# A change to a kernel

A Trainium2 kernel in raw Bass. Each change is traced through the code before it is run; then its result is given, and at the end why.

## The inputs

From the reference program:

~~~python
D_MODEL = 1024
BATCH = 1
SEQ = 1024
DEPTH = 2
DEC_BATCH = 8
DEC_SEQ = 1
PAST_LEN = 2048
PAGE_SIZE = 128
N_AB = (DEPTH + 1) // 2
N_C = DEPTH // 2
D_A = D_MODEL // 2
DK_A = 128
H_A = D_A // DK_A
DV_A = D_A // H_A
CHUNK_A = 64
D_B = D_MODEL // 2
HD_B = 64
H_B = D_B // HD_B
N_KV_B = 2
REP_B = H_B // N_KV_B
CMP_BLOCK = 32
CMP_STRIDE = 16
CMP_HIDDEN = 2 * HD_B
SEL_BLOCK = 64
N_SEL = 16
N_LOCAL = 2
WINDOW = 512
WIN_BLOCK = 128
QB_SEL = 64
D_C = D_MODEL
CHUNK_C = 128
G_C = 8
GC_DIM = D_C // G_C
D_FF = 4 * D_MODEL
A_COLS = 4 * D_A
KV_COLS = 2 * N_KV_B * HD_B
B_COLS = D_B + 3 * KV_COLS + 3 * H_B
AB_COLS = A_COLS + B_COLS
ATT_SCALE = HD_B ** -0.5
EPS = 1e-6
BIG = 1e6
kernel_name = "hgrn2_nsa_gmlp_hybrid_step"
_drawn_inputs = setup_inputs
def setup_inputs(seed: int = 0) -> dict:
    key = jax.random.key(seed)
    ks = jax.random.split(key, 32)
    nrm = lambda k, shape, scale: jax.random.normal(k, shape, jnp.float32) * scale
    n_pages = PAST_LEN // PAGE_SIZE
    n_pool = (DEC_BATCH * n_pages * 5) // 4
    w_buf = min(WINDOW, PAST_LEN)
    page_table = jax.random.permutation(ks[0], n_pool)[:DEC_BATCH * n_pages].reshape(DEC_BATCH, n_pages).astype(jnp.int32)
    return {
        "x_prompt": nrm(ks[1], (BATCH, SEQ, D_MODEL), 1.0),
        "x_sample": nrm(ks[2], (DEC_BATCH, DEC_SEQ, D_MODEL), 1.0),
        "cache_cmp_kv": nrm(ks[3], (N_AB, n_pool, PAGE_SIZE, 2, N_KV_B, HD_B), 1.0),
        "cache_sel_kv": nrm(ks[4], (N_AB, n_pool, PAGE_SIZE, 2, N_KV_B, HD_B), 1.0),
        "state_win_kv": nrm(ks[5], (N_AB, DEC_BATCH, w_buf, 2, N_KV_B, HD_B), 1.0),
        "state_hgrn": nrm(ks[6], (N_AB, DEC_BATCH, H_A, DK_A, DV_A), 0.5),
        "page_table": page_table,
        "norm_mix": 1.0 + nrm(ks[7], (DEPTH, D_MODEL), 0.1),
        "norm_ffn": 1.0 + nrm(ks[8], (DEPTH, D_MODEL), 0.1),
        "norm_final": 1.0 + nrm(ks[9], (D_MODEL,), 0.1),
        "w_in_ab": nrm(ks[10], (N_AB, D_MODEL, AB_COLS), D_MODEL ** -0.5),
        "w_out_ab": nrm(ks[11], (N_AB, D_A + D_B, D_MODEL), (D_A + D_B) ** -0.5),
        "hgrn_lower_bounds": nrm(ks[12], (N_AB, D_A), 0.5),
        "hgrn_norm": 1.0 + nrm(ks[13], (N_AB, DV_A), 0.1),
        "cmp_pe": nrm(ks[14], (N_AB, 2, CMP_BLOCK, HD_B), 0.1),
        "cmp_w1": nrm(ks[15], (N_AB, 2, CMP_BLOCK * HD_B, CMP_HIDDEN), (CMP_BLOCK * HD_B) ** -0.5),
        "cmp_w2": nrm(ks[16], (N_AB, 2, CMP_HIDDEN, HD_B), CMP_HIDDEN ** -0.5),
        "w_in_c": nrm(ks[17], (N_C, D_MODEL, 2 * D_C), D_MODEL ** -0.5),
        "ln_c_g": 1.0 + nrm(ks[18], (N_C, D_C), 0.1),
        "ln_c_b": nrm(ks[19], (N_C, D_C), 0.1),
        "w_s": nrm(ks[20], (N_C, G_C, CHUNK_C, CHUNK_C), CHUNK_C ** -0.5),
        "b_s": 1.0 + nrm(ks[21], (N_C, G_C, CHUNK_C), 0.1),
        "w_out_c": nrm(ks[22], (N_C, D_C, D_MODEL), D_C ** -0.5),
        "w_ffn1": nrm(ks[23], (DEPTH, D_MODEL, D_FF), D_MODEL ** -0.5),
        "w_ffn2": nrm(ks[24], (DEPTH, D_FF, D_MODEL), D_FF ** -0.5),
    }
def setup_inputs(seed=0):
    import zlib
    import numpy as np
    out = dict(_drawn_inputs(seed))
    spreads = {}
    factors = {}
    for name, (base, spread) in spreads.items():
        noise = np.random.default_rng([zlib.crc32(name.encode()), seed]).standard_normal(out[name].shape)
        drawn = base * np.exp(spread * noise) if base else spread * noise
        out[name] = __import__('jax').numpy.asarray(drawn.astype(out[name].dtype))
    for name, factor in factors.items():
        out[name] = (out[name] * factor).astype(out[name].dtype)
    return out
~~~

## The kernel

This version passes the check below. Parts that the changes do not touch are left out, as marked.

~~~python
from contextlib import ExitStack
import concourse.bass as bass
from concourse import mybir
F32 = mybir.dt.float32
F32R = mybir.dt.float32r
BF16 = mybir.dt.bfloat16
I32 = mybir.dt.int32
U8 = mybir.dt.uint8
ALU = mybir.AluOpType
ACT = mybir.ActivationFunctionType
AX = mybir.AxisListType
P = 128
D = 1024
SEQ = 1024
NB = 8
T = SEQ + NB
TC = T // 3
KT = D // P
NT = SEQ // P
NH = 4
HB = 8
PAST = 2048
WIN = 512
NCMP_P = 63
NCMP_S = 127
# ... lines 26 to 28 left out
UNIT = 1024
def build(nc, x_prompt, x_sample, cache_cmp, cache_sel, state_win, state_hgrn, page_table,
# ... lines 31 to 35 left out
    with ctx:
        A = KT * T * 4
        base = (nc.sbuf_base + 31) // 32 * 32
        R_H = base
        R_X = R_H + A
        R_W = R_X + 2 * A
        R_G = R_W + 2 * 4 * UNIT + 4 * 8 * UNIT
        R_C = R_G + 2 * A
        def at(name, off, shape, dt=F32):
            return nc.alloc_sbuf_tensor_at(name, shape, dt, offset=off)
        cpos = [R_C]
        def const(name, shape, dt=F32):
# ... lines 48 to 57 left out
        psum = ctx.enter_context(nc.psum_tensor("psum", [P, 8, 512], F32))
# ... lines 59 to 137 left out
        def link(eng, ins):
            s, k = (dve_c, "dve") if eng == "dve" else (act_c, "act")
            chain[k] += 1
            ins.then_inc(s, 1)
            return s, chain[k]
# ... lines 143 to 155 left out
        def sp_units(sp, first, sources, rows=8):
# ... lines 157 to 204 left out
        def t_product(pe, slot, bset, rhs, k0, kn, stride, c0, inc, tiles=None, release=None):
# ... lines 206 to 217 left out
        def t_product_pair(pe, slot, rhs, inc, tiles, inside, freed=None):
# ... lines 219 to 425 left out
        def act_ffn(act, layer, first):
            g0 = layer * FFG
            with act.Fori(0, FFG) as g:
                for j in range(4):
                    act.wait_ge(unit_done, g * 8 + (first + j + 1))
# ... lines 431 to 446 left out
        def dve_ffn(dve, layer, first, behind=None):
# ... lines 448 to 450 left out
            def group(g, behind, thirdwise=False):
                for j in range(4):
# ... lines 453 to 455 left out
                    dve.tensor_tensor(alo[:, j, :], frel[:, j % 2, :], ahi[:, j, :].bitcast(F32),
                                      ALU.subtract).then_inc(f_act, 1)
                for n in range(8):
                    if n % 2 == 0:
                        dve.wait_ge(part_done, g * 4 + (part_base[layer] + n // 2 + 1))
                    else:
                        dve.wait_ge(unit_done, g * 8 + (first + 4 + n // 2 + 1))
# ... lines 463 to 492 left out
        def sp_gmlp(sp):
# ... lines 494 to 497 left out
            sp.dma_start(lng[:, :], ln_c_g[0:1, :].to_broadcast([P, D])).then_inc(c_in, 16)
            sp.dma_start(lnb[:, :], ln_c_b[0:1, :].to_broadcast([P, D])).then_inc(c_in, 16)
# ... lines 500 to 569 left out
        def act_gmlp(act):
# ... lines 571 to 589 left out
            for k in range(KT):
                act.wait_ge(c_us, k + 1)
                act.activation(uT[:, k, :], uT[:, k, :], ACT.Gelu_apprx_tanh).then_inc(c_u, 1)
                if k == 0:
                    act.wait_ge(c_st, 9)
                    act.activation(vagg[:, :, 2], vagg[:, :, 1], ACT.Sqrt, bias=epsc[:, 0:1]).then_inc(c_sd, 1)
            for g in range(8):
                act.wait_ge(c_y, g + 1)
                act.activation(xhi[:, g, :], uT[:, g, :], ACT.Copy).then_inc(c_hi, 1)
        def dve_gmlp(dve):
# ... lines 600 to 608 left out
            for t in range(NT + 1):
                m = P if t < NT else NB
                src = vC[:, t, :] if t < NT else vCs[:, :]
# ... lines 612 to 624 left out
            for t in range(NT + 1):
                m = P if t < NT else NB
                src = vC[:, t, :] if t < NT else vCs[:, :]
# ... lines 628 to 632 left out
                dve.tensor_tensor(src, src, lnb[0:m, :], ALU.add).then_inc(c_vn, 1)
# ... lines 634 to 661 left out
        H = NH * T * 4
        qT = at("qT", R_G, [P, NH, T])
        fT = at("fT", R_G + H, [P, NH, T])
        gT = at("gT", R_G + 2 * H, [P, NH, T])
        qB = at("qB", R_G + 3 * H, [P, NH, T])
# ... lines 667 to 672 left out
        wg_raw = at("wg_raw", R_H + 28512, [P, KT, 24])
        wgs = at("wgs", R_H + 29280, [P, KT, 56], F32R)
# ... lines 675 to 680 stand in the diff
        att = at("att", R_H + 19296, [P, 4 * NT, 64])
        hS = at("hS", R_H + 19296, [P, 2, NH, P])
# ... lines 683 to 689 left out
        umask = at("umask", R_G + A + 12 * T, [P, 8, P])
        LEVELS = 7
        a_ps = sem("ab_scaled")
# ... lines 693 to 704 left out
        V_PAIR = {0: 0, 4: 256}
        AB_END = phases["ab_n"] + 10
        def sp_ab(sp):
# ... lines 708 to 714 left out
                             hT[:, 2 * x:2 * x + 2, :].rearrange("p k t -> p (k t)")).then_inc(s_spill, 16)
            sp_units(sp, phases["ab_t"] + 8, units[8:])
# ... lines 717 to 724 stand in the diff
                sp.wait_ge(a_v, 9 * (x + 2))
                cols = slice(256 * x, 256 * x + 256)
                sp.dma_start(kvs[0:SEQ, cols].rearrange("(i p) c -> p i c", p=P), kvst[:, :, :]).then_inc(a_st, 16)
                sp.dma_start(kvs[SEQ:T, cols], kvst_s[:, :]).then_inc(a_st, 16)
                dst = prompt[x][0, 0].rearrange("(i p) a g d -> p i (a g d)", p=P)
                sp.dma_start(dst, kvst[:, :, :] if x < 2 else kvst[:, 4:8, :]).then_inc(a_st, 16)
                if x < 2:
                    dst = sample[x][0].rearrange("b t a g d -> (b t) (a g d)")
                else:
                    dst = win_sample[0, :, WIN - 1].rearrange("b a g d -> b (a g d)")
                sp.dma_start(dst, kvst_s[:, :]).then_inc(a_st, 16)
        def pe_ab(pe):
            first = phases["ab_t"]
            assert first == 0
# ... lines 739 to 742 left out
            for u in range(2, 16):
                pe.wait_ge(w_ready, u + 1)
                pe.wait_ge(a_ps, u - 1)
                t_product(pe, u % 4, u % 2, (xhi, xlo), 0, KT, P, 0, unit_done)
            pe.wait_ge(a_wgs, 4)
            pe.wait_ge(a_ps, 15)
# ... lines 749 to 754 left out
            for pair in range(5):
# ... lines 756 to 759 left out
                for t in range(NT + 1):
# ... lines 761 to 763 left out
                    if n == 3:
                        pe.wait_ge(a_ps, 16)
# ... lines 766 to 775 left out
        def act_ab(act):
            act_spread(act, 0, qB[:, NH - 1, :])
            act.wait_ge(s_lb0, 1)
            act.activation(lbound[:, 0, :], lbound[:, 1, :], ACT.Exp).then_inc(s_lb, 1)
            for u in range(12):
                kind, j = u // 4, u % 4
                x = (qT, gT, fT)[kind][:, j, :]
                act.wait_ge(a_ps, u + 1)
# ... lines 784 to 789 stand in the diff
                act.activation(gates[0:m, t, :], psum[0:m, 6, 24 * t:24 * t + 24], ACT.Sigmoid,
                               scale=rstd[0:m, 2, t:t + 1]).then_inc(a_gs, 1)
        def dve_gate_weights(dve):
            dve.wait_ge(a_wg, 16)
            link("dve", dve.memset(fold[:, :], 0.0))
            dve.tensor_copy(wgs[:, :, 24:32], zeroc[:, 0:1].unsqueeze(2).to_broadcast([P, KT, 8])).then_inc(a_wgs, 1)
# ... lines 796 to 799 left out
            dve.tensor_tensor(wgs[:, :, 32:56], wg_raw[:, :, :], wgs[:, :, 0:24].bitcast(F32), ALU.subtract)\
# ... lines 801 to 810 left out
        def dve_ab(dve):
            small_lb = small[:, 5 * KT + 1:5 * KT + 1 + NH]
            dve.tensor_tensor(lbound[:, 1, :], small_lb, small_lb, ALU.subtract).then_inc(s_lb0, 1)
            dve.wait_ge(n_R, 1)
            for u in range(16):
                kind, j = u // 4, u % 4
                dve.wait_ge(unit_done, u + 1)
                dst = thirds((qT, gT, fT, qB)[kind][:, j, :])
                r = thirds(qB[:, NH - 1, :])
                if kind < 3:
                    dve.tensor_tensor(dst, pset(u % 2), r, ALU.mult).then_inc(a_ps, 1)
                else:
                    dve.scalar_tensor_tensor(dst, pset(u % 2), 0.125, r, ALU.mult, ALU.mult).then_inc(a_ps, 1)
# ... lines 824 to 834 left out
            for pair in range(5):
                u = phases["ab_n"] + 2 * pair
                for t in range(NT + 1):
# ... lines 838 to 840 left out
                    src = psum[0:(P if t < NT else NB), n % 6, 0:256]
                    if t < NT:
                        dve.wait_ge(part_done, 8 * pair + t + 1)
                        dst = vH[:, t, V_PAIR[pair]:V_PAIR[pair] + 256] if pair in V_PAIR else kvst[:, t, :]
                    else:
                        dve.wait_ge(unit_done, u + 2)
                        dst = vHs[:, V_PAIR[pair]:V_PAIR[pair] + 256] if pair in V_PAIR else kvst_s[:, :]
                    m = P if t < NT else NB
                    dve.tensor_scalar(dst, src, rstd[0:m, 2, t:t + 1], None, ALU.mult).then_inc(a_v, 1)
# ... lines 850 to 860 left out
        g_S = sem("state_updated")
# ... lines 862 to 873 left out
        g_sS = sem("sample_states_updated")
# ... lines 875 to 897 left out
        def dve_masks(dve):
            dve.wait_ge(s_lm, LM_POOL)
            for b in range(2):
                r = slice(64 * b, 64 * b + 64)
                dve.tensor_copy(diag[r, :], ident[r, r]).then_inc(s_lm, 1)
                dve.tensor_copy(lmask[r, 1, :], umask[r, 0, r]).then_inc(s_lm, 1)
                for l in range(2, LEVELS):
# ... lines 905 to 910 stand in the diff
        prow = at("prow", R_W + 16384, [P, NT, 4, P])
        kcT_s = at("kcT_s", R_W + 32768, [P, NB, NCMP_S])
        vcs = at("vcs", R_W + 36864, [P, NB, P])
        hid = at("hid", R_H + 29536, [P, 2, 2, 128])
# ... lines 915 to 918 left out
        kcTp = const("kcTp", [P, 2, NCMP_P])
        vcp = const("vcp", [P, 2, 64])
        hbias = const("hbias", [P, 2])
        pt = const("pt", [P, P], I32)
# ... lines 923 to 927 left out
        m_kn = sem("new_rows_landed")
# ... lines 929 to 931 left out
        m_rows = [sem("rows_landed0"), sem("rows_landed1")]
        m_rowp = sem("prompt_rows_landed")
        m_pr = sem("rows_permuted")
        m_T = sem("rows_transposed")
        m_xp = sem("row_pairs_ready")
        m_h = sem("cmp_hidden_product")
        m_hg = sem("cmp_hidden_ready")
# ... lines 939 to 944 left out
        q_mv = sem("prompt_queries_moved")
# ... lines 946 to 949 left out
        GROUPS_BEFORE = [sum(job_tiles(x) for x in range(c)) for c in range(NB + 2)]
        def half_groups(x):
            c, k = divmod(x, 2)
            n = job_tiles(c) // 2
            first = GROUPS_BEFORE[c] + k * n
            return [(first + r, r // 2, r % 2) for r in range(n)]
        JOINED = 6
# ... lines 957 to 964 stand in the diff
            for gi, h, g in half_groups(x)[part]:
                dve.wait_ge(m_xp, gi + 1)
                lo, hi = (0, 31) if h == 0 else (31, 63)
                dve.tensor_tensor(diff[:, :, g, lo:hi], even[:, :, g, lo + 1:hi + 1], odd[:, :, g, lo:hi], ALU.subtract)\
                    .then_inc(m_df, 1)
                dve.wait_ge(m_df, MADE_ONCE + 2 * (gi - half_groups(JOINED)[0][0]) + 1)
                m = slice(32 * h, 32 * h + 32)
                dve.tensor_tensor(even[:, :, g, m], even[:, :, g, m], odd[:, :, g, m], ALU.subtract).then_inc(m_df, 1)
        def pool_index(pool):
# ... lines 974 to 977 left out
            pool.affine_select(out=cmpmask[:, :, :], in_=cmpmask[:, :, :], compare_op=ALU.is_ge, fill=NEG,
                               base=-31, pattern=[[P, NT], [-16, NCMP_P]], channel_multiplier=1)\
                .then_inc(m_cm, 1)
        def dve_index(dve):
            dve.wait_ge(m_pt, 16)
            dve.wait_ge(m_io, 1)
            v = pt[:, :].rearrange("p (n q) -> p n q", q=4)
# ... lines 985 to 987 left out
        def dve_iota(dve):
            dve.wait_ge(m_io, 1)
            for q in range(4):
# ... lines 991 to 1004 stand in the diff
                pool.indirect_dma_start(out=dst[:, i, :], out_offset=None, in_=view,
                                        in_offset=bass.IndirectOffsetOnAxis(ap=idx[:, b * 4 + i:b * 4 + i + 1], axis=0))\
                    .then_inc(sem_, 16)
        def pool_mid(pool):
            def low(c):
                pool.wait_ge(g_hi, c + 1)
                t = slice(c * P, (c + 1) * P) if c < NT else slice(SEQ, T)
                pool.tensor_tensor(xlo[:, 0:NH, t], gT[:, :, t], xhi[:, 0:NH, t].bitcast(F32), ALU.subtract)\
# ... lines 1013 to 1016 left out
            hv = hatt[:, :, 0:SEQ].rearrange("p h (c t) -> p c h t", t=P)
            pool.memset(hv[:, :, :, 0:64], 0.0).then_inc(g_z, 1)
            pool.wait_ge(q_mv, 16)
            pool.wait_ge(m_w, 48)
            for k in range(2):
                pool.memset(xp[k][:, 2, :, :, 63:64], 0.0).then_inc(m_df, 1)
                pool.tensor_tensor(wab[k][:, :, :], w1c[:, k, 0:8, :], w1c[:, k, 8:16, :], ALU.add).then_inc(m_df, 1)
            for c in range(NT + 1):
                low(c)
        def dve_cmp_outputs(dve, c):
            dve.wait_ge(m_o, c + 1)
            if c == 0:
                dve.tensor_copy(kcTp[:, :, :].rearrange("p g n -> p (g n)"), psum[:, 4, 0:2 * NCMP_P]).then_inc(m_oe, 1)
                dve.tensor_copy(vcp[0:NCMP_P, :, :].rearrange("p g d -> p (g d)"), psum[0:NCMP_P, 4, P:2 * P])\
                    .then_inc(m_oe, 1)
            else:
                dve.tensor_copy(kcT_s[:, c - 1, :], psum[:, 4, 0:NCMP_S]).then_inc(m_oe, 1)
                dve.tensor_copy(vcs[0:NCMP_S, c - 1, :], psum[0:NCMP_S, 4, P:2 * P]).then_inc(m_oe, 1)
        def dve_mid(dve):
            def place(l, j):
                n = 4 * l + j
                dve.wait_ge(g_mm, n + 1)
                src = psum[:, 5 + n % 2, :].rearrange("p (x t) -> p x t", x=8)
                dst = att[:, 8 * j:8 * j + 8, :]
# ... lines 1041 to 1046 left out
            def update(l, a):
# ... lines 1048 to 1053 left out
                shape = [P, NH, 256 // m, m]
# ... lines 1055 to 1063 left out
            def sample_state(b):
                dve.wait_ge(g_sv, b + 1)
                dve.wait_ge(g_sp, b + 1)
                for h in range(NH):
                    last = dve.scalar_tensor_tensor(hSs[:, b, h, :], psum[:, 7, h * P:(h + 1) * P],
                                                    kE[:, h, SEQ + b:SEQ + b + 1], hSs[:, b, h, :],
# ... lines 1070 to 1072 left out
                last.then_inc(g_sS, 1)
            def permute(c, half):
                dve.wait_ge(m_rows[half], 128 * c)
                dve.wait_ge(m_T, half_groups(2 * c - 1)[min(2 * half + 1, job_tiles(c - 1) // 2 - 1)][0] + 1)
                for e in range(2):
                    ins = dve.tensor_copy(
                        prow[:, 4 * half:4 * half + 4, :, :].rearrange("p m a (e d) -> p m a e d", e=2)[:, :, :, e, :],
                        rows[:, half, :, 256 * e:256 * e + 256].rearrange("p m (a d) -> p m a d", a=4))
                    if e == 0:
                        link("dve", ins)
# ... lines 1083 to 1089 stand in the diff
                both = psum[:, 2 + k, 256:384].rearrange("p (g m) -> p g m", g=2)[:, :, 0:n]
                s, v = link("dve", dve.tensor_copy(p2s[:, :, 0:n], both))
                dve.wait_ge(s, v)
                for z in range(2):
                    own_ = psum[:, 2 + k, 128 * z:128 * z + 128].rearrange("p (g m) -> p g m", g=2)[:, :, 0:n]
                    dst = hid[:, k, :, :].rearrange("p g (m z) -> p z g m", z=2)[:, z, :, 0:min(n, 64)]
                    ins = dve.tensor_tensor(dst, own_, p2s[:, :, 0:n], ALU.add)
# ... lines 1097 to 1099 left out
            def state(c):
                dve.wait_ge(g_kv, c + 1)
                src = psum[:, 6, :].rearrange("p (h e) -> p h e", h=NH)
                if c == 0:
                    dve.tensor_copy(hS[:, 0, :, :], src).then_inc(g_S, 1)
                    return
                dve.wait_ge(g_S, c)
# ... lines 1107 to 1112 left out
                last.then_inc(g_S, 1)
# ... lines 1114 to 1118 left out
            def normed(c):
# ... lines 1120 to 1123 left out
                dve.tensor_tensor(on[:, :, :], psum[:, 7, :].rearrange("p (h e) -> p h e", h=NH),
                                  hss[:, 2, :].unsqueeze(2).to_broadcast([P, NH, P]), ALU.mult).then_inc(g_on, 1)
# ... lines 1126 to 1157 left out
            dve.scalar_tensor_tensor(gT[:, :, SEQ:T], oss[:, 0, :].rearrange("p (h b) -> p h b", h=NH), hgain,
                                     gT[:, :, SEQ:T], ALU.mult, ALU.mult).then_inc(g_ys, 1)
# ... lines 1160 to 1180 left out
            joined(14)
            permute(NB, 1)
            differences(dve, 16)
            dve_cmp_outputs(dve, 6)
            joined(15)
            dve_keys(dve)
# ... lines 1187 to 1194 stand in the diff
            def pairs(x, part=slice(0, 4)):
                c, k = divmod(x, 2)
                for gi, half, g in half_groups(x)[part]:
# ... lines 1198 to 1224 stand in the diff
                    act.wait_ge(g_kv, c)
                act.activation(kbT[:, :, :].rearrange("p h t -> p (h t)"), psum[:, 5, :], ACT.Copy).then_inc(g_kev, 1)
            def high(c):
                act.wait_ge(g_y, c + 1)
                t = slice(c * P, (c + 1) * P)
                act.activation(xhi[:, 0:NH, t], gT[:, :, t], ACT.Copy).then_inc(g_hi, 1)
            def permute(c, half):
                if c == 0:
                    act.wait_ge(m_rowp, 32)
                else:
                    act.wait_ge(m_rows[half], 128 * c)
# ... lines 1236 to 1242 left out
                ins.then_inc(m_pr, 1)
            def decayed(b):
                for h in range(NH):
                    ins = act.activation(hSs[:, b, h, :], hSs[:, b, h, :], ACT.Copy, scale=fT[:, h, SEQ + b:SEQ + b + 1])
# ... lines 1247 to 1250 left out
            act.dma_start(w1c[:, :, :, :], cmp_w1[0].rearrange("k (j p) h -> p k j h", p=P)).then_inc(m_w, 16)
            act.dma_start(hSs[:, :, :, :], state_hgrn[0].rearrange("b h d e -> d b h e")).then_inc(g_sin, 16)
            permute(0, 0)
            act.wait_ge(q_mv, 16)
            pairs(0)
# ... lines 1256 to 1263 stand in the diff
            for b in range(3):
                decayed(b)
            for l in range(2, LEVELS):
                x = l - 2
                if l == 6:
                    act.wait_ge(g_sS, NB)
                    act.dma_start(hgrn_sample[0].rearrange("b h d e -> d b h e"), hSs[:, :, :, :]).then_inc(g_sst, 16)
                    act.wait_ge(g_so, 1)
                    link("act", act.activation(oss[:, 0, :], psum[:, 7, 0:NH * NB], ACT.Copy))
                    act.activation(oss[:, 1, :], psum[:, 7, 0:NH * NB], ACT.Square).then_inc(g_ssq, 1)
                pairs(x + 1)
                if l == 6:
# ... lines 1276 to 1279 left out
                    act.activation(hv[64:P, :, :, 64:P], av[64:P, :, :, :], ACT.Copy).then_inc(g_ha, 1)
                    act.activation(hv[0:64, :, :, 0:64], av[0:64, :, :, :], ACT.Copy).then_inc(g_ha, 1)
# ... lines 1282 to 1304 left out
            for c in range(NT):
# ... lines 1306 to 1310 left out
                act.activation(hss[:, 1, :], hss[:, 0, :], ACT.Sqrt, bias=epsc[:, 0:1], scale=1.0 / P).then_inc(g_std, 1)
# ... lines 1312 to 1318 left out
            high(NT - 1)
            act.wait_ge(g_ys, 1)
# ... lines 1321 to 1330 stand in the diff
            n = NCMP_P if c == 0 else NCMP_S
            pe.wait_ge(m_hg, 2 * c + 2)
            if c >= 1:
                pe.wait_ge(m_oe, 2 * c)
            for g in range(2):
                hk = hid[:, 0, g, 0:n]
# ... lines 1337 to 1342 left out
            for g in range(2):
                last = pe.matmul(psum[0:n, 4, P + 64 * g:P + 64 * g + 64], hid[:, 1, g, 0:n],
                                 w2c[:, 1, :], start=True, stop=True)
            last.then_inc(m_o, 1)
        def pe_mid(pe):
# ... lines 1348 to 1371 left out
            def transposes(x, gi, half, g):
                c, k = divmod(x, 2)
                pe.wait_ge(m_pr, GROUPS_BEFORE[c] // 4 + half + 1)
                if gi >= 2:
                    pe.wait_ge(m_xp, gi - 1)
                for q in range(4):
                    last = pe.transpose(psum[:, gi % 2, q * P:(q + 1) * P], prow[:, 4 * half + q, 2 * k + g, :],
                                        ident[:, :])
# ... lines 1380 to 1411 stand in the diff
                    if q < len(follow):
                        transposes(x + 1, *follow[q])
                    if between:
                        between(q)
            def spread(b):
                if b >= 1:
                    pe.wait_ge(g_sS, b)
                pe.matmul(psum[:, 7, :], ident[0:NB, b:b + 1].to_broadcast([NB, P]), vHs[:, :],
# ... lines 1420 to 1459 left out
            pe.wait_ge(g_sS, NB)
# ... lines 1461 to 1470 left out
            for c in range(NT):
# ... lines 1472 to 1474 left out
                else:
                    pe.wait_ge(g_S, c)
# ... lines 1477 to 1506 left out
                pe_keys(pe, 2 * q + 1)
# ... lines 1508 to 1516 stand in the diff
            for e in range(2):
                sp.dma_start(rows[:, 0, :, 256 * e:256 * e + 256],
                             kvs[0:SEQ, 0:256].rearrange("(m p e) c -> e p m c", p=P, e=2)[e]).then_inc(m_rowp, 16)
            sp.dma_start(pe_rows[:, :], cmp_pe[0].rearrange("k (j e) d -> (k j) (e d)", e=2)).then_inc(m_w, 16)
# ... lines 1521 to 1526 stand in the diff
            sp.wait_ge(g_S, NT)
            store(sp, hgrn_prompt[0, 0].rearrange("h d e -> d h e"), hS[:, (NT - 1) % 2, :, :])
            sp.wait_ge(s_out, stores[0])
# ... lines 1530 to 1541 stand in the diff
        kdup = at("kdup", R_G + 32768, [P, NT, 4, 2, 64])
# ... lines 1543 to 1551 stand in the diff
        nmax = at("nmax", R_H + 28960, [P, 4, 4])
        psm = at("psm", R_H + 26784, [P, 2, HB])
# ... lines 1554 to 1559 left out
        for i in range(NT):
# ... lines 1561 to 1563 left out
            for x, (tile, place) in enumerate(SAMPLE_STEPS):
# ... lines 1565 to 1600 left out
        p_kd = sem("keys_high")
        p_kl = sem("keys_low")
# ... lines 1603 to 1612 left out
        p_tl = sem("output_low_half")
        def pe_keys(pe, n):
# ... lines 1615 to 1624 stand in the diff
            for n in range(8):
# ... lines 1626 to 1632 stand in the diff
            for branch in range(2):
                for copy_ in range(2):
# ... lines 1635 to 1637 left out
        def dve_keys_low(dve, first, end):
            for n in range(first, end):
# ... lines 1640 to 1646 stand in the diff
            for odd in range(2):
                r, o = slice(64 * odd, 64 * odd + 64), slice(64 - 64 * odd, 128 - 64 * odd)
                heads = qhl[:, i % 2, :, :].rearrange("p (j a) t -> p a j t", a=2)[:, odd, :, :]
# ... lines 1650 to 1656 stand in the diff
            for q, high, low in query_parts(i):
                act.activation(high, q, ACT.Copy).then_inc(p_qh, 1)
        def dve_queries(dve, i):
            dve.wait_ge(p_qh, 2 * i + 2)
            for q, high, low in query_parts(i):
                dve.tensor_tensor(low, q, high.bitcast(F32), ALU.subtract).then_inc(p_ql, 1)
        def pe_nsa(pe):
            pe.wait_ge(m_oe, 2)
            pe.wait_ge(p_kl, 8)
            pe.wait_ge(m_cm, 2)
            pe.wait_ge(q_mv, 32)
            def scores(n):
# ... lines 1669 to 1671 left out
                if k >= 2:
                    prev = SOFT[k - 2]
                    if jobs[prev][0] == "c":
                        pe.wait_ge(p_cs, jobs[prev][1] + 1)
# ... lines 1676 to 1682 stand in the diff
                                  cmpmask[:, i:i + 1, :].to_broadcast([P, 4, NCMP_P]), start=True, stop=True)
                    for h in range(HB):
                        r = slice(64 * (h % 2), 64 * (h % 2) + 64)
                        c0 = (h // 2) * NCMP_P
                        last = pe.matmul(psum[:, B + h % 2, c0:c0 + NCMP_P], queries(i)[r, h // 2, :],
                                         kcTp[r, h // 4, :], start=False, stop=True, skip_group_check=True)
# ... lines 1689 to 1693 left out
                bg = (0 if kind == "s" else 2) + h // 4
# ... lines 1695 to 1705 left out
                for b0 in range(0, nb, 4):
# ... lines 1707 to 1713 left out
                    if edge:
                        last = pe.matmul(psum[:, bank, 0:P], identb[:, :], window_neg[:, :], start=False, stop=True,
                                         skip_group_check=True)
                    if diag_:
                        c0 = (nb - 1 - b0) * P
                        last = pe.matmul(psum[:, bank, c0:c0 + P], identb[:, :], causal_neg[:, :], start=False, stop=True,
                                         skip_group_check=True)
                last.then_inc(p_qk, 1)
            def transposes(n):
# ... lines 1723 to 1727 left out
                for b0 in range(0, blocks(jobs[n]), 4):
# ... lines 1729 to 1731 left out
                    if u == 1:
                        pe.wait_ge(p_kl, 8)
# ... lines 1734 to 1791 left out
        def act_nsa(act):
            def softmax(n):
# ... lines 1794 to 1808 left out
                for m in range(hn):
                    last = act.activation(pbuf[:, k % 2, m * w:m * w + w], s[:, m * w:m * w + w], ACT.Exp,
                                          bias=nmax[:, k % 4, m:m + 1], accum_out=psm[:, x, h + m:h + m + 1])
                last.then_inc(p_p, 1)
            def evacuate(n):
                kind, i, h = jobs[n]
                if kind == "t":
                    act.wait_ge(p_T, banks_done(n))
                    act.activation(xhi[:, 4:8, i * P:(i + 1) * P],
                                   psum[:, 4 + first_bank[n] % 2, :].rearrange("p (u t) -> p u t", u=4),
                                   ACT.Copy).then_inc(p_ea, 1)
# ... lines 1820 to 1845 left out
        def dve_nsa(dve):
            def maxima(n):
# ... lines 1848 to 1851 left out
                if kind == "c":
# ... lines 1853 to 1859 left out
                    dve.tensor_tensor(pc[:, :, :].rearrange("p (a j) n -> p a j n", a=2), s_,
                                      cst[:, 0, :].rearrange("p (a j) -> p a j", a=2).unsqueeze(3)
                                      .to_broadcast([P, 2, 4, NCMP_P]), ALU.subtract).then_inc(p_cs, 1)
# ... lines 1863 to 1869 left out
            def low_half(n):
                kind, i, h = jobs[n]
                dve.wait_ge(p_ea, banks_done(n))
                dve.tensor_tensor(xlo[:, 4:8, i * P:(i + 1) * P],
                                  psum[:, 4 + first_bank[n] % 2, :].rearrange("p (u t) -> p u t", u=4),
                                  xhi[:, 4:8, i * P:(i + 1) * P].bitcast(F32), ALU.subtract).then_inc(p_tl, 1)
            def combine(n):
# ... lines 1877 to 1880 left out
                if kind == "c":
# ... lines 1882 to 1894 left out
                    dve.tensor_tensor(out.rearrange("p (j a d) -> p a j d", j=4, a=2),
                                      psum[:, 6 + gq % 2, :].rearrange("p (j a d) -> p a j d", j=4, a=2),
                                      cst[:, 3, :].rearrange("p (a j) -> p a j", a=2).unsqueeze(3)
                                      .to_broadcast([P, 2, 4, 64]), ALU.mult).then_inc(p_cb, 1)
# ... lines 1899 to 2177 left out
        def pe_sample(pe):
# ... lines 2179 to 2234 left out
            def values(p):
# ... lines 2236 to 2239 left out
                for e in range(4):
                    for i in range(4):
                        t = slice(32 * i, 32 * i + 32)
                        if selected(p):
                            last = pe.matmul(psum[t, (6, 3)[n // 4], 0:P], pts[:, n % 4, e, t],
                                             srows[BUFFER[n]][:, i, 256 * e + P:256 * e + 2 * P],
                                             start=(n % 4 == 0 and e == 0), stop=(n % 4 == 3 and e == 3),
                                             skip_group_check=True)
                        else:
                            b = 4 * n + i
                            last = pe.matmul(psum[t, 7, P * n:P * n + P], ptw[:, n, e, t],
                                             wrow[(b // 2) % 2][:, b % 2, e, P:2 * P], start=(e == 0), stop=(e == 3),
                                             skip_group_check=True)
                done(last)
            def other_branches():
                pe.wait_ge(sD, DVE_S["ow"])
                pe.matmul(psum[:, 7, 256:256 + R], ident[:, :], zeroc[:, 0:1].to_broadcast([P, R]), start=True, stop=False,
                          skip_group_check=True)
                for b in range(NB):
                    c = slice(256 + b * HB, 256 + b * HB + HB)
                    pe.matmul(psum[:, 7, c], vcs[0:NCMP_S, b, :], ptc[0:NCMP_S, b * HB:(b + 1) * HB], start=False, stop=False,
                              skip_group_check=True)
# ... lines 2262 to 2302 left out
            done(pe.matmul(psum[:, 7, 256:256 + R], kvnew[:, 384:512], pnT[:, :], start=False, stop=True,
                           skip_group_check=True))
# ... lines 2305 to 2569 left out
        def dve_last(dve):
            dve.wait_ge(y_gr, 16)
            for s in range(NT + 1):
# ... lines 2573 to 2577 left out
                dst = ytok[:, t, :] if t < NT else ytok_s[:, :]
# ... lines 2579 to 2761 left out
    for i, shape in enumerate(_OUTS):
# ... lines 2763 to 2766 left out
~~~

## The check

Each version is built for the chip and then run in the instruction-level simulator with its race detector on. The run must end, and the outputs must be finite and agree with the reference within bounds. A version can fail by a data race, a semaphore race, a deadlock, NaN or inf, wrong values, a read of memory that it has not written, or a refusal by the build. The simulator fills memory that was never written with NaN and refuses most reads of bytes that still belong to an earlier tile.

## Change 1, to the kernel above

~~~diff
--- before.py
+++ after.py
@@ -675,6 +675,7 @@
         fold = at("fold", R_H + 31072, [56, 24])
         kvs = nc.dram_tensor("kv_scratch", [T, 768], F32, kind="Internal").ap()
         q_spill = nc.dram_tensor("q_spill", [P, NH * T], F32, kind="Internal").ap()
+        q0 = at("q0", R_H + 16384, [P, NH, P])
         kE = at("kE", R_X, [P, NH, T])
         hatt = at("hatt", R_X + A, [P, NH, T])
         hSs = at("hSs", R_X + A, [P, NB, NH, P])
@@ -717,8 +718,6 @@
             sp.wait_ge(s_spill, 16 * 4)
             sp.dma_start(wg_raw[:, :, :], wcols(w, 3328, 24)).then_inc(a_wg, 16)
             sp_units(sp, phases["ab_n"], [wcols(w, N_COLS[j // 2] + P * (j % 2), P) for j in range(10)])
-            sp.wait_ge(a_ps, 16)
-            sp.dma_start(q_spill, qB[:, :, :].rearrange("p h t -> p (h t)")).then_inc(q_mv, 16)
             prompt = [cmp_prompt, sel_prompt, win_prompt]
             sample = [cmp_sample, sel_sample]
             for x in range(3):
@@ -784,6 +783,8 @@
                 act.activation(x, x, (ACT.Silu, ACT.Silu, ACT.Sigmoid)[kind]).then_inc(a_ev, 1)
             act.wait_ge(a_g, 1)
             act.activation(thirds(gateT[:, :]), psum[0:56, 0:3, 0:TC], ACT.Copy).then_inc(a_gs, 1)
+            act.wait_ge(a_ps, 16)
+            act.dma_start(q_spill, qB[:, :, :].rearrange("p h t -> p (h t)")).then_inc(q_mv, 16)
             act.wait_ge(a_g, 2)
             for t in range(NT + 1):
                 m = P if t < NT else NB
@@ -905,6 +906,7 @@
                     dve.tensor_tensor(lmask[r, l, :], umask[r, l - 1, r], umask[r, l - 2, r], ALU.subtract)\
                         .then_inc(s_lm, 1)
         xp = [at("xp0", R_G + 3 * H, [P, 3, 8, 2, 64]), at("xp1", R_X + H, [P, 3, 8, 2, 64])]
+        xq = [at("xq0", R_G + 3 * H, [P, 2, SEQ]), at("xq1", R_X + H, [P, 2, SEQ])]
         wab = [at("wab0", R_G + 3 * H + 12288, [P, 8, P]), at("wab1", R_X + H + 12288, [P, 8, P])]
         w1c = at("w1c", R_X + A + H, [P, 2, 16, P])
         rows = at("rows", R_W, [P, 2, 4, 512])
@@ -957,8 +959,6 @@
         MADE_ONCE = 4
         def made(x):
             return MADE_ONCE + 2 * (half_groups(x)[-1][0] - half_groups(JOINED)[0][0] + 1)
-        def pairs_of(x):
-            return 33 if x < 2 else 64
         def differences(dve, x, part=slice(0, 4)):
             c, k = divmod(x, 2)
             even, odd, diff = xp[k][:, 0, :, :, :], xp[k][:, 1, :, :, :], xp[k][:, 2, :, :, :]
@@ -991,14 +991,15 @@
                 s, v = link("dve", dve.tensor_scalar(iotm[32 * q:32 * q + 32, :], iot[32 * q:32 * q + 32, :], -32.0 * q,
                                                      None, ALU.add))
             dve.wait_ge(s, v)
-        def pages(eng, table, dst, b, tiles, sem_):
-            for i in tiles:
-                for k in range(2):
-                    page = eng.value_load(pt[0:1, 16 * b + 2 * i + k:16 * b + 2 * i + k + 1],
-                                          min_val=0, max_val=table.shape[0] - 1)
-                    eng.dma_start(dst[64 * k:64 * k + 64, i % dst.shape[1], :],
-                                  table[bass.ds(page, 1)].rearrange("n (m e) a g d -> (n m) (e a g d)", e=2))\
-                        .then_inc(sem_, 16)
+        def page_numbers(eng, table, b, tiles):
+            return [eng.value_load(pt[0:1, 16 * b + 2 * i + k:16 * b + 2 * i + k + 1],
+                                   min_val=0, max_val=table.shape[0] - 1) for i in tiles for k in range(2)]
+        def pages(eng, table, dst, numbers, sem_):
+            for n, page in enumerate(numbers):
+                i, k = divmod(n, 2)
+                eng.dma_start(dst[64 * k:64 * k + 64, i, :],
+                              table[bass.ds(page, 1)].rearrange("n (m e) a g d -> (n m) (e a g d)", e=2))\
+                    .then_inc(sem_, 16)
         def gather(pool, table, dst, b, sem_):
             view = table.rearrange("n (m e) a g d -> (n m) (e a g d)", e=4)
             for i in range(4):
@@ -1083,7 +1084,7 @@
                 ins.then_inc(m_pr, 1)
             def joined(x):
                 c, k = divmod(x, 2)
-                n = pairs_of(x)
+                n = 64
                 dve.wait_ge(m_h, x + 1)
                 if c >= 1:
                     dve.wait_ge(m_o, c)
@@ -1187,8 +1188,8 @@
             differences(dve, 17)
             joined(16)
             dve_cmp_outputs(dve, 7)
+            dve_queries(dve, 0)
             dve_keys_low(dve, 0, 6)
-            dve_queries(dve, 0)
             joined(17)
             dve_keys_low(dve, 6, 8)
         def act_mid(act):
@@ -1198,27 +1199,29 @@
                     act.wait_ge(m_T, gi + 1)
                     if c >= 1:
                         act.wait_ge(m_h, x - 1)
-                    act.activation(xp[k][:, 0:2, :, g, 32 * half:32 * half + 32],
-                                   psum[:, gi % 2, :].rearrange("p (m z e) -> p z e m", z=2, e=8), ACT.Copy)\
-                        .then_inc(m_xp, 1)
+                    if x < JOINED:
+                        dst = xq[k][:, g, :].rearrange("p (e n) -> p e n", e=8)[:, :, 64 * half:64 * half + 64]
+                        src = psum[:, gi % 2, :].rearrange("p (n e) -> p e n", e=8)
+                    else:
+                        dst = xp[k][:, 0:2, :, g, 32 * half:32 * half + 32]
+                        src = psum[:, gi % 2, :].rearrange("p (m z e) -> p z e m", z=2, e=8)
+                    act.activation(dst, src, ACT.Copy).then_inc(m_xp, 1)
             def gelu(x):
                 c, k = divmod(x, 2)
                 n = NCMP_P if c == 0 else NCMP_S
-                d = hid[:, k, :, :].rearrange("p g (m z) -> p z g m", z=2)
-                m = 32 if c == 0 else 64
-                if x >= JOINED:
+                if x < JOINED:
+                    act.wait_ge(m_h, x + 1)
+                    w = NCMP_P + 2 if c == 0 else NCMP_S
+                    src = psum[:, 2 + k, 0:2 * w].rearrange("p (g n) -> p g n", g=2)[:, :, 0:n]
+                else:
                     act.wait_ge(m_hp, x - JOINED + 1)
-                    src = d
-                else:
-                    act.wait_ge(m_h, x + 1)
-                    src = psum[:, 2 + k, 0:256].rearrange("p (z g m) -> p z g m", z=2, g=2)
+                    src = hid[:, k, :, 0:n]
                 if c == 0:
-                    s, v = link("act", act.activation(hbias[:, k:k + 1], src[:, 0, 0, 32:33], ACT.Copy))
+                    s, v = link("act", act.activation(hbias[:, k:k + 1], psum[:, 2 + k, 64:65], ACT.Copy))
                     act.wait_ge(s, v)
                 elif x < JOINED:
                     act.wait_ge(m_o, c)
-                act.activation(d[:, :, :, 0:m], src[:, :, :, 0:m], ACT.Gelu_apprx_tanh,
-                               bias=hbias[:, k:k + 1]).then_inc(m_hg, 1)
+                act.activation(hid[:, k, :, 0:n], src, ACT.Gelu_apprx_tanh, bias=hbias[:, k:k + 1]).then_inc(m_hg, 1)
             def keys(c):
                 act.wait_ge(g_kT, c + 1)
                 if c >= 1:
@@ -1256,8 +1259,8 @@
             act.wait_ge(m_pe, 1)
             for k in range(2):
                 for s in range(2):
-                    act.activation(xp[k][:, s, :, :, 32],
-                                   psum[:, 4, 16 * k + 8 * s:16 * k + 8 * s + 8].unsqueeze(2).to_broadcast([P, 8, 2]),
+                    act.activation(xq[k][:, :, :].rearrange("p g (e n) -> p g e n", e=8)[:, :, :, 64 + s],
+                                   psum[:, 4, 16 * k + 8 * s:16 * k + 8 * s + 8].unsqueeze(1).to_broadcast([P, 2, 8]),
                                    ACT.Copy).then_inc(m_pv, 1)
             act.wait_ge(g_sin, 16)
             act.wait_ge(g_f0, NH)
@@ -1321,10 +1324,11 @@
             act.activation(xhi[:, 0:NH, SEQ:T], gT[:, :, SEQ:T], ACT.Copy).then_inc(g_hi, 1)
             for x in range(14, 17):
                 pairs(x + 1)
+                if x == 16:
+                    act.wait_ge(m_pr, GROUPS_BEFORE[NB] // 4 + 2)
+                    act.wait_ge(q_mv, 32)
+                    act_queries(act, 0)
                 gelu(x)
-            act.wait_ge(m_pr, GROUPS_BEFORE[NB] // 4 + 2)
-            act.wait_ge(q_mv, 32)
-            act_queries(act, 0)
             act_keys(act)
             gelu(17)
         def pe_cmp_outputs(pe, c):
@@ -1380,32 +1384,28 @@
                 last.then_inc(m_T, 1)
             def half(x, between=None):
                 c, k = divmod(x, 2)
-                n = pairs_of(x)
+                n = NCMP_P + 2 if c == 0 else NCMP_S
                 follow = half_groups(x + 1) if x + 1 < HALVES else []
                 pe.wait_ge(m_xp, half_groups(x)[-1][0] + 1)
                 if x >= JOINED + 2:
                     pe.wait_ge(m_hp, x - JOINED - 1)
                 elif c >= 1:
                     pe.wait_ge(m_hg, x - 1)
-                o = psum[:, 2 + k, 0:384].rearrange("p (z g m) -> p z g m", z=3, g=2)
+                xv = xq[k][:, :, :].rearrange("p g (e n) -> p g e n", e=8)
+                o = psum[:, 2 + k, 0:2 * n].rearrange("p (g n) -> p g n", g=2)
+                o3 = psum[:, 2 + k, 0:384].rearrange("p (z g m) -> p z g m", z=3, g=2)
                 for q in range(4):
                     if x < JOINED:
                         for j in range(4 * q, 4 * q + 4):
-                            if j < 8:
-                                last = pe.matmul(o[:, 0:2, :, 0:n], w1c[:, k, j, :], xp[k][:, 0:2, j, :, 0:n],
-                                                 start=(j == 0), stop=(j == 7))
-                                continue
-                            pe.matmul(o[:, 0, :, 0:n], w1c[:, k, j, :], xp[k][:, 1, j - 8, :, 0:n], start=False, stop=True,
-                                      skip_group_check=True)
-                            last = pe.matmul(o[:, 1, :, 0:n - 1], w1c[:, k, j, :], xp[k][:, 0, j - 8, :, 1:n], start=False,
-                                             stop=True, skip_group_check=True)
+                            s = j // 8
+                            last = pe.matmul(o, w1c[:, k, j, :], xv[:, :, j % 8, s:s + n], start=(j == 0), stop=(j == 15))
                     else:
                         for i in range(6 * q, 6 * q + 6):
                             z, weights, first, operand = ((2, wab[k], 0, 1), (0, w1c[:, k, :, :], 0, 0),
                                                           (1, w1c[:, k, :, :], 8, 2))[i // 8]
                             if i in (0, 8):
                                 pe.wait_ge(m_df, made(x) if i else MADE_ONCE)
-                            last = pe.matmul(o[:, z, :, :], weights[:, first + i % 8, :], xp[k][:, operand, i % 8, :, :],
+                            last = pe.matmul(o3[:, z, :, :], weights[:, first + i % 8, :], xp[k][:, operand, i % 8, :, :],
                                              start=(i % 8 == 0), stop=(i % 8 == 7))
                     if q == 3:
                         last.then_inc(m_h, 1)
@@ -1508,9 +1508,10 @@
             half(17, nsa_keys)
         def sp_mid(sp):
             def fetch(c, half):
+                numbers = page_numbers(sp, cache_cmp[0], c - 1, range(4 * half, 4 * half + 4))
                 if c >= 2 or half == 0:
                     sp.wait_ge(m_pr, GROUPS_BEFORE[c - 1] // 4 + half + 1)
-                pages(sp, cache_cmp[0], rows[:, half, :, :], c - 1, range(4 * half, 4 * half + 4), m_rows[half])
+                pages(sp, cache_cmp[0], rows[:, half, :, :], numbers, m_rows[half])
             sp.wait_ge(m_pt, 16)
             sp.wait_ge(unit_done, AB_END)
             sp.wait_ge(a_st, 64 * 3)
@@ -1521,6 +1522,10 @@
             sp.dma_start(w2c[:, :, :], cmp_w2[0].rearrange("k p d -> p k d")).then_inc(m_w, 16)
             for c, half in ((1, 1), (1, 0), (2, 0), (2, 1), (3, 0), (3, 1)):
                 fetch(c, half)
+            q_back = q_spill.rearrange("p (h t) -> p h t", h=NH)
+            sp.wait_ge(q_mv, 16)
+            sp.wait_ge(g_sS, NB)
+            sp.dma_start(q0[:, :, :], q_back[:, :, 0:P]).then_inc(q_mv, 16)
             for c in range(4, NB + 1):
                 fetch(c, 0)
                 fetch(c, 1)
@@ -1530,12 +1535,8 @@
             sp.wait_ge(g_o, NT)
             sp.dma_start(kvp[:, :, :], kvs[0:SEQ, 256:768].rearrange("(i p) c -> p i c", p=P)).then_inc(p_kv, 16)
             sp.dma_start(kvnew[:, :], kvs[SEQ:T, :]).then_inc(m_kn, 16)
-            q_back = q_spill.rearrange("p (h t) -> p h t", h=NH)
-            sp.wait_ge(q_mv, 16)
-            sp.wait_ge(m_pr, GROUPS_BEFORE[NB] // 4 + 2)
-            sp.dma_start(q01[:, :, :], q_back[:, :, 0:2 * P]).then_inc(q_mv, 16)
             sp.wait_ge(m_h, 17)
-            sp.dma_start(qB[:, :, 2 * P:T], q_back[:, :, 2 * P:T]).then_inc(m_kn, 16)
+            sp.dma_start(qB[:, :, P:T], q_back[:, :, P:T]).then_inc(m_kn, 16)
         kh = at("kh", R_G, [P, 4, SEQ], F32R)
         kl = at("kl", R_W + 16384, [P, 4, SEQ], F32R)
         kvp = at("kvp", R_G + 16384, [P, NT, 512])
@@ -1543,9 +1544,8 @@
         pbuf = at("pbuf", R_G + 32768, [P, 2, SEQ])
         ptb = at("ptb", R_G + 40960, [P, 2, SEQ])
         qhl = at("qhl", R_W, [P, 2, HB, P], F32R)
-        q01 = at("q01", R_W + 8192, [P, NH, 2 * P])
         def queries(i):
-            return (q01, qB)[i >= 2][:, :, i * P:(i + 1) * P]
+            return qB[:, :, i * P:(i + 1) * P] if i else q0[:, :, :]
         ob = at("ob", R_H + 20480, [P, 2, 512])
         pc = at("pc", R_H + 24576, [P, HB, NCMP_P])
         cst = at("cst", R_H + 26624, [P, 4, HB])
@@ -1615,10 +1615,12 @@
             bg, half = n // 2, n % 2
             if n == 0:
                 pe.wait_ge(p_dup, 4)
-            if n >= 2:
-                pe.wait_ge(p_kl, n - 1)
+            if n == 1:
+                pe.wait_ge(g_S, NT)
+            if n >= 3:
+                pe.wait_ge(p_kl, n - 2)
             for q in range(4):
-                last = pe.transpose(psum[:, 5 + n % 2, q * P:(q + 1) * P],
+                last = pe.transpose(psum[:, 5 + n % 3, q * P:(q + 1) * P],
                                     kdup[:, 4 * half + q, bg, :, :].rearrange("p a d -> p (a d)"), ident[:, :])
             last.then_inc(p_kT, 1)
         def act_keys(act):
@@ -1626,7 +1628,7 @@
                 bg, half = n // 2, n % 2
                 act.wait_ge(p_kT, n + 1)
                 c = slice(512 * half, 512 * half + 512)
-                act.activation(kh[:, bg, c], psum[:, 5 + n % 2, :], ACT.Copy).then_inc(p_kd, 1)
+                act.activation(kh[:, bg, c], psum[:, 5 + n % 3, :], ACT.Copy).then_inc(p_kd, 1)
         def dve_keys(dve):
             dve.wait_ge(p_kv, 16)
             dve.wait_ge(g_lo, NT + 1)
@@ -1640,7 +1642,7 @@
                 bg, half = n // 2, n % 2
                 dve.wait_ge(p_kd, n + 1)
                 c = slice(512 * half, 512 * half + 512)
-                dve.tensor_tensor(kl[:, bg, c], psum[:, 5 + n % 2, :], kh[:, bg, c].bitcast(F32), ALU.subtract)\
+                dve.tensor_tensor(kl[:, bg, c], psum[:, 5 + n % 3, :], kh[:, bg, c].bitcast(F32), ALU.subtract)\
                     .then_inc(p_kl, 1)
         def query_parts(i):
             parts = []
@@ -1650,7 +1652,7 @@
                 parts.append((queries(i)[r, :, :], heads[r, :, :], heads[o, :, :]))
             return parts
         def act_queries(act, i):
-            if i == 2:
+            if i == 1:
                 act.wait_ge(m_kn, 32)
             if i >= 2:
                 act.wait_ge(p_qk, soft_no[job_no[("w", i - 2, HB - heads_of(i - 2))]] + 1)
@@ -1676,7 +1678,7 @@
                     else:
                         pe.wait_ge(p_p, k - 1)
                 if kind == "c":
-                    if i == 2:
+                    if i == 1:
                         pe.wait_ge(m_kn, 32)
                     for odd in range(2):
                         pe.matmul(psum[:, B + odd, 0:4 * NCMP_P].rearrange("p (h n) -> p h n", h=4), identb[:, :],
~~~

### Trace

1. Hunks in order.
- `q0` added at `R_H + 16384`, [P,4,128] F32, 2048 bytes.
- The `q_spill` store moves from the SP queue to the ACT queue (`a_ps`, `q_mv`).
- `xq` added over the first 8192 bytes of each `xp`; `pairs_of` goes.
- `pages` splits into `page_numbers` and `pages`; `fetch` loads page registers before its `m_pr` wait.
- `joined` takes `n = 64`.
- `dve_queries(dve, 0)` moves before `dve_keys_low(0, 6)`; `act_queries(act, 0)` moves before `gelu(16)`.
- `pairs`, `gelu`, the positional columns and `half` change layout for x < 6 (PSUM banks 0-1, 2-3).
- SP loads `q0` after `g_sS`; `q01` goes; `qB` reloads from column P; the `m_kn` wait moves to i == 1.
- Key transposes rotate over banks 5, 6, 7 instead of 5, 6.

2. Spill. `act.wait_ge(a_ps, 16)` precedes the DMA, and the sixteenth `a_ps` is the last `qB` product, so the whole of `qB` is written. The ACT queue may issue an HWDGE copy. Can ACT stall there? It already passed `a_g` 1; PE's gate product needs `a_ps` 15, and DVE gives 16 without needing ACT's later gate work in the printed loop. The first overwriters of `qB` (`xp0`, `wab0`) come from Pool after `pool.wait_ge(q_mv, 16)` and from ACT after `act.wait_ge(q_mv, 16)`. The full 16 means the data landed, by the Trainium skill's DMA page. Closed.

3. `q0` bytes. Its range is R_H+16384 to R_H+18432. The declarations of neighbours are left out. Sizes agree with one layout: `vH` [P,8,512] takes 16384 bytes, `vHs` with 512 columns takes 2048, `gates` [P,9,24] takes 864, and 16384+2048+864 = 19296, where `att` starts. Under it, `q0` lies on `vHs`. The printed reader of `vHs` is `spread(b)`, into bank 7; `sample_state(b)` waits `g_sv` and then increments `g_sS`. `sp.wait_ge(g_sS, NB)` therefore follows all eight reads. The guard matches exactly that alias. The hidden declarations keep this from being fully proved.

4. Does the new `g_sS` wait on SP deadlock? SP has issued pages for c = 1 to 3 and then holds c = 4. ACT itself stops at `if l == 6: act.wait_ge(g_sS, NB)` before `pairs(5)`. DVE `permute(4, half)` waits `m_T` for groups of half 7, and those transposes wait on `m_xp` of pairs that ACT evacuates after that stop. So no c = 4 row can be consumed before `g_sS` reaches 8. No cycle.

5. `q_mv` is used twice. SP waits 16 before issuing the second DMA, so the second cannot help meet a wait for 16, and 32 needs both in full. Pool or ACT arriving late at the 16 wait merely sees a larger value. Ordered.

6. `fetch`. `pt` is a const loaded by `m_pt`, waited before any fetch, so loading before `m_pr` reads nothing new. Slots: c = 1, half 1 has tiles 4 to 7; formerly i % 4 gave 0 to 3, now `divmod(n, 2)` gives the same with k = n % 2. Eight register values are live together; nothing printed bounds that, and the Trainium skill does not say. In `fetch`, writes to `rows` still follow `m_pr` for `c >= 2 or half == 0`, as before.

7. `xq` layout. Size is 2·1024·4 = 8192 bytes; `xp` operand 2 starts at 8192, so Pool's memset of column 63 and `wab` at 12288 are untouched. One group's 512 PSUM columns are (n e) = 64·8. The old order (m z e) is n = 2m + z, the same source. x = 0: r = 0, 1 gives half 0, g 0 and 1, columns 0..63. Positional values go to columns 64 and 65, source [P,8] broadcast to [P,2,8], matching the destination slice; `m_pv` still gets four increments.

8. `half`. For x = 0, n = 65: j = 0..7 reads columns 0..64, j = 8..15 reads 1..65. All of 0..65 are written. Output n < 63 is w[j]x[n] + w[8+j]x[n+1]; output 64 is the positional bias; output 63 is mixed and unused. For x = 2, n = 127: reads 0..126 and 1..127, all overwritten by half 0 and half 1. Free size is 130 or 254, within one bank. Flags are `start` at j = 0 only, so the clear of the bank precedes every add. The PE wait on `m_pv` is in left-out lines and its count is unchanged.

9. Reuse. `pairs(2)` waits `m_h` 1, after half 0; `pairs(6)` waits `m_h` 5, after half 4 read `xq0`. `xp0` operands 0 and 1 are then filled as 32 + 32 columns, and `differences` waits `m_xp`. Bank 2: half(6) falls to `elif c >= 1`, waiting `m_hg` 5, after gelu(4).

10. `gelu`. c = 0: width 65, slice 0..62 into `hid[..., 0:63]`, bias from column 64, chained by `link`; the single `m_hg` follows both reads. c = 1: width 127. x ≥ 6 works in place on 0..126. `pe_cmp_outputs` reads `0:n` only, so column 127 of `hid` is not needed. `joined` runs only for x ≥ 6, where the old `pairs_of` also gave 64.

11. Reordering near the end. ACT: pairs(17), `m_pr` final, `q_mv` 32, queries(0), gelu(16), keys, gelu(17). DVE: differences(17), joined(16), outputs(7), queries(0), keys_low(0..5). DVE's `p_qh` 2 needs ACT past pairs(17), which needs only PE transposes in half(16) and a `permute(NB, 1)` already earlier on DVE. gelu(16) needs joined(16), which is earlier on DVE. `qhl[:, 0]` covers R_W..R_W+4096, rows half 0, whose last permute is covered by `m_pr`. Closed.

12. Keys. n = 0, 1, 2 use banks 5, 6, 7; n = 3 waits `p_kl` 1, meaning the low half of n = 0 is done; n = 7 waits 5, from n = 4. The index n % 3 appears in all three of `pe_keys`, `act_keys`, `dve_keys_low`. Does bank 7 still have a reader at n = 2? `dve_keys` waits `g_lo` NT + 1, which follows `g_hi` and `g_y` of every chunk, hence DVE's `normed` reads; `p_dup` 4 carries this to PE. `g_S` NT is waited by SP ahead of the `p_kv` load that `dve_keys` needs, so it adds no cycle. PE needs at most `p_kl` 5 in half 17, and DVE supplies six before joined(17).

13. `qB` reload. Columns P:T over `xp0` and `wab0` wait `m_h` 17, half 16 being their last PE reader. `queries(i)` for i ≥ 1 is guarded by `m_kn` 32 at i == 1 on ACT and on PE; DVE follows `p_qh`. i = 0 uses `q0` under `q_mv` 32. Both DMAs on `m_kn` are needed for 32.

14. Weighing. No printed line gives a fault. The riskiest new access is the `q0` load over the sample values, closed by `sp.wait_ge(g_sS, NB)` together with the size arithmetic; the remaining doubt is hidden tenants of that range, hidden callers of removed names, and eight live registers. The forecast is a pass.

Verdict before the run: it passes the check (chance of passing: 82 in 100).

### Result

The version passed the check. It also gave the right result on a Trainium2 chip.

## Why change 1 passed

A near version deadlocked:

~~~text
DeadlockException: Deadlock detected!
simulate(): machine quiescent with 43 timeline(s) still parked — deadlock:
  core 0 I-11665: parked on SemWait { wait: SyncWait { sync_type: semaphore, id: 221, ant_name: Some("keys_doubled"), wait_mode: sem_ge_imm, wait_value: Some(4), wait_reg: None }, receive_overhead_ns: 29 }
  core 0 I-2124: parked on SemWait { wait: SyncWait { sync_type: semaphore, id: 232, ant_name: Some("probs_evacuated"), wait_mode: sem_ge_imm, wait_value: Some(67), wait_reg: None }, receive_overhead_ns: 0 }
[cut]
~~~

From that version to this one:

~~~diff
--- before.py
+++ after.py
@@ -1185,9 +1185,9 @@
             dve_cmp_outputs(dve, 6)
             joined(15)
-            dve_queries(dve, 0)
             dve_keys(dve)
             differences(dve, 17)
             joined(16)
             dve_cmp_outputs(dve, 7)
+            dve_queries(dve, 0)
             dve_keys_low(dve, 0, 6)
             joined(17)
@@ -1325,8 +1325,9 @@
             for x in range(14, 17):
                 pairs(x + 1)
+                if x == 16:
+                    act.wait_ge(m_pr, GROUPS_BEFORE[NB] // 4 + 2)
+                    act.wait_ge(q_mv, 32)
+                    act_queries(act, 0)
                 gelu(x)
-            act.wait_ge(m_pr, GROUPS_BEFORE[NB] // 4 + 2)
-            act.wait_ge(q_mv, 32)
-            act_queries(act, 0)
             act_keys(act)
             gelu(17)
~~~

The easiest place to break is the hand-over of query block 0 between ACT and DVE. `dve_queries(dve, 0)` waits `p_qh` 2, and only `act_queries(act, 0)` supplies that. `gelu(16)` waits `m_hp` 16 - 6 + 1 = 11, which `joined(16)` on DVE leads to.

Here ACT runs `act_queries(act, 0)` after `pairs(17)` and before `gelu(16)`, and DVE runs `dve_queries(dve, 0)` after `joined(16)`. Neither waits for something the other holds behind its own wait. What DVE needs from ACT before that is also ahead of `act_queries` there: `pairs(17)` for `differences(dve, 17)` in the same trip, and `gelu(15)` for `dve_cmp_outputs(dve, 7)` one trip earlier.

In the near version DVE stood in `dve_queries(dve, 0)`, ahead of `dve_keys` and `joined(16)`, while ACT stood in `gelu(16)`, ahead of `act_queries`. That is a cycle. The message fits: `keys_doubled`, by its name and wait value `p_dup` (the declaration is left out), never reached 4, because `dve_keys` came after the blocked line, so `pe.wait_ge(p_dup, 4)` parked; the wait for 67 on `probs_evacuated` is likely a later victim. The part of the message that is shown does not name the ACT and DVE pair. The rule comes from the code: each engine's stream is in order.

The trace in hindsight. The forecast was right. Step 11 decided it: it traces the order of `act_queries`, `gelu(16)`, `joined(16)` and `dve_queries`.

Step 11 is false in "which needs only PE transposes in half(16)": `pairs(17)` also waits `m_h` 17 - 1 = 16, from `half(15)`, and `act_queries` also follows `q_mv` 32, which needs the `q0` load. Both are met earlier, so the finding stands.

Step 3 rests on hidden declarations, as do parts of step 7 (`job_tiles`) and step 12 (`normed`, `p_dup`). The pass settles, for the build and simulator, the doubts over other users of `q0`'s bytes, remaining callers of removed names and eight page registers. The chip run also gave the right result.

To carry over. When a producer and consumer pair is moved between two in-order engine streams, list the waits ahead of each in its new place and check that neither engine waits for something the other issues only after its own blocked line.
